# A change to a kernel

A Trainium2 kernel in Tile. Each change is traced through the code before it is run; then its result is given, and at the end why.

## The inputs

From the reference program:

~~~python
D_MODEL = 2048
BATCH = 1
SEQ = 128
DEPTH = 1
DEC_BATCH = 1
DEC_SEQ = 256
PAST_LEN = 128
GRID_W = 64
HEAD_DIM = 128
N_HEADS_A = 8
W_A = N_HEADS_A * HEAD_DIM
GROUP_DIM = 128
N_GROUPS_F = 4
W_F = N_GROUPS_F * GROUP_DIM
N_GROUPS_C = 4
W_C = N_GROUPS_C * GROUP_DIM
CHUNK = 128
MAX_WIN_R = 8
WIN_C = 16
QBLK = 128
D_FF = 4 * D_MODEL
N_MOD = 6
IN_WIDTH = 3 * W_A + W_F + 2 * W_C + 3 * D_MODEL
RMS_EPS = 1e-6
kernel_name = "hybrid_natten_fnet_gmlp_diffusion_step"
_first_inputs = setup_inputs
_narrow_inputs = setup_inputs
~~~

The reference program's inputs, by name, type and shape:

~~~text
x_prompt: float32 [1, 128, 2048]
x_sample: float32 [1, 256, 2048]
cache_k: float32 [1, 1, 128, 8, 128]
cache_v: float32 [1, 1, 128, 8, 128]
c: float32 [1, 2048]
c_ctx: float32 [2048]
w_ada: float32 [1, 2048, 12288]
b_ada: float32 [1, 12288]
g_pre_mix: float32 [1, 2048]
g_post_mix: float32 [1, 2048]
g_pre_mlp: float32 [1, 2048]
g_post_mlp: float32 [1, 2048]
w_in: float32 [1, 2048, 10752]
rpb: float32 [1, 8, 15, 31]
g_sgu: float32 [1, 4, 128]
w_spatial: float32 [1, 4, 128, 128]
b_spatial: float32 [1, 4, 128]
w_br_a: float32 [1, 1024, 2048]
w_br_f: float32 [1, 512, 2048]
w_br_c: float32 [1, 512, 2048]
w_out: float32 [1, 2048, 2048]
w_mlp1: float32 [1, 2048, 8192]
w_mlp2: float32 [1, 8192, 2048]
~~~

## The kernel

This version passes the check below. Parts that the changes do not touch are left out, as marked.

~~~python
import math
from collections import deque
from contextlib import ExitStack
import numpy as np
import concourse.bass as bass
import concourse.tile as tile
from concourse import mybir
from concourse._compat import with_exitstack
from concourse.masks import make_identity
F32 = mybir.dt.float32
F32R = mybir.dt.float32r
AF = mybir.ActivationFunctionType
ALU = mybir.AluOpType
AX = mybir.AxisListType
P = 128
D = 2048
KT = D // P
TOK = 384
NT = 3
SEG = ((0, 0, 128), (1, 128, 384))
EPS = 1e-6
NH = 8
GW = 64
WIN_C = 16
NEG = -3.0e38
OFF_Q, OFF_K, OFF_V, OFF_F, OFF_U, OFF_VG = 0, 1024, 2048, 3072, 3584, 4096
OFF_G = (4608, 4608 + 2048, 4608 + 4096)
@with_exitstack
def hybrid_layer_kernel(ctx: ExitStack, tc: tile.TileContext, I: dict, O: dict):
    nc = tc.nc
    PS = bass.MemoryType.PSUM
    cst = ctx.enter_context(tc.tile_pool(name="cst", bufs=1))
    area = ctx.enter_context(tc.tile_pool(name="area", bufs=1))
    wp = ctx.enter_context(tc.tile_pool(name="wp", bufs=3))
    tp = ctx.enter_context(tc.tile_pool(name="tp", bufs=2))
    pacc = ctx.enter_context(tc.tile_pool(name="pacc", bufs=6, space=PS))
    pmis = ctx.enter_context(tc.tile_pool(name="pmis", bufs=2, space=PS))
    dram = ctx.enter_context(tc.tile_pool(name="dram", bufs=1, space=bass.MemoryType.DRAM))
# ... lines 39 to 44 left out
    def ktv(w):
        return w.rearrange("(k p) n -> p k n", p=P)
    def acc_tile(name):
        return pacc.tile([P, 512], F32, tag="acc", name=name)
    def mis_tile(name):
        return pmis.tile([P, 512], F32, tag="mis", name=name)
    def tt(eng, out, a, b, op):
        eng.tensor_tensor(out=out, in0=a, in1=b, op=op)
    def f32(ap):
        return ap.bitcast(F32)
    def split(full, hi, lo):
        nc.scalar.copy(out=hi, in_=full)
        tt(nc.vector, lo, full, f32(hi), ALU.subtract)
    R_BUFS = 3
    H_BUFS = 4
    N_EARLY = 6
    stream = []
    state = {"done": 0, "dma": 0}
    halves = deque()
    raws = {}
    late = deque()
    urgent = deque()
    side = deque()
    delayed = []
    early = {"n": 0}
    def emit_dma(i):
        _, w, k0, nk, c0, nc_ = stream[i][:6]
        if i < early["n"]:
            raw = early_raw[i % N_EARLY]
        else:
            raw = wp.tile([P, 1024], F32, tag="raw", name=f"raw{i}", bufs=R_BUFS)
        nc.sync.dma_start(
            out=raw[:, :nk * nc_].rearrange("p (k n) -> p k n", k=nk),
            in_=ktv(w)[:, k0:k0 + nk, c0:c0 + nc_],
        )
        raws[i] = raw
    def advance():
        i = state["done"]
        if i < early["n"]:
            last_dma = min(i + N_EARLY - 1, early["n"] + R_BUFS - 1)
        else:
            last_dma = i + R_BUFS - 1
        while state["dma"] <= min(last_dma, len(stream) - 1):
            emit_dma(state["dma"])
            state["dma"] += 1
        e = stream[i]
        state["done"] += 1
        raw = raws.pop(i)
        if e[0] == "W":
            for hf in range(e[3] * e[5] // 512):
                hi = wp.tile([P, 512], F32R, tag="whi", name=f"whi{i}_{hf}", bufs=H_BUFS)
                lo = wp.tile([P, 512], F32R, tag="wlo", name=f"wlo{i}_{hf}", bufs=H_BUFS)
                split(raw[:, hf * 512:(hf + 1) * 512], hi, lo)
                halves.append((hi, lo))
        else:
            e[6](raw)
    def next_half():
        while not halves:
            advance()
        h = halves.popleft()
        while len(halves) < H_BUFS - 2 and state["done"] < len(stream):
            advance()
        return h
    def slot():
        for _ in range(1 if len(late) <= 6 else 2 if len(late) <= 12 else 3):
            if late:
                late.popleft()()
        for d in list(delayed):
            d[0] -= 1
            if d[0] <= 0:
                delayed.remove(d)
                urgent.extend(d[1])
        if urgent:
            urgent.popleft()()
        elif side:
            side.popleft()()
    def flush():
        while late:
            late.popleft()()
    def WA(w, nkt, c0):
        return [("W", w, k, 4, c0, 256) for k in range(0, nkt, 4)]
    def WB(w, k0, nkt, c0):
        return [("W", w, k, 2, c0, 512) for k in range(k0, k0 + nkt, 2)]
    ident = cst.tile([P, P], F32, name="ident")
    make_identity(nc, ident)
    ones = cst.tile([P, P], F32, name="ones")
    nc.vector.memset(ones, 1.0)
    mhalf = cst.tile([P, 16], F32, name="mhalf")
    nc.vector.memset(mhalf, -0.5)
    bT = cst.tile([P, 6, 16], F32, name="bT")
    cT = cst.tile([P, 32], F32, name="cT")
    vT = cst.tile([P, 52], F32, name="vT")
    silT = cst.tile([P, 2, 16], F32, name="silT")
    modT = cst.tile([P, 6, 2, 16], F32, name="modT")
    A1 = cst.tile([P, 2, 16], F32, name="A1")
    A2 = cst.tile([P, 2, 16], F32, name="A2")
    a1 = cst.tile([P, 2, 16], F32, name="a1")
    st = cst.tile([P, 32], F32, name="st")
    ssq3 = cst.tile([P, NT, 4], F32, name="ssq3")
# ... lines 144 to 147 left out
    def bc2(v16):
        return v16.unsqueeze(1).to_broadcast([P, 2, v16.shape[1]])
    def rsqrt_mean(out, ssq, n, count):
        nc.vector.tensor_scalar(out=out, in0=ssq, scalar1=1.0 / count, scalar2=EPS,
                                op0=ALU.mult, op1=ALU.add)
        nc.gpsimd.tensor_tensor(out=out, in0=out, in1=mhalf[:, :n], op=ALU.pow)
    def diag(dst, r):
        tt(nc.vector, dst, ident.unsqueeze(1).to_broadcast([P, NT, P]), r.unsqueeze(2).to_broadcast([P, NT, P]), ALU.mult)
    def nop():
        pass
    hA = area.tile([P, 2, 16, TOK], F32R, tag="A", name="hA")
    bx = area.tile([P, 16 * 386], F32, tag="B1", name="bx")
    er = [area.tile([P, 8 * 386], F32, tag=f"B2{c}", name=f"er{c}") for c in "ab"]
    S1 = area.tile([P, 4, 1536], F32, tag="S1", name="S1a")
    xT = area.tile([P, 16, TOK], F32, tag="S2", name="xT")
    x_nat = bx[:, 0:NT * D].rearrange("p (t d) -> p t d", t=NT)
    xn = bx[:, 0:NT * D].rearrange("p (k t) -> p k t", t=TOK)
    early_raw = [er[i // 3][:, i % 3 * 1024:(i % 3 + 1) * 1024] for i in range(N_EARLY)]
    spill = dram.tile([P, 16, TOK], F32, name="spill")
    row16 = lambda v: v.rearrange("(k p) -> k p", p=P)
    vc = tp.tile([P, P], F32, tag="ta", name="vc", bufs=1)
    vg_ = tp.tile([P, P], F32, tag="tb", name="vgains", bufs=1)
    vb = tp.tile([P, P], F32, tag="sq", name="vbias")
# ... lines 171 to 182 left out
    nc.vector.tensor_copy(out=cT, in_=pv[:, 0:32])
    nc.scalar.activation(out=silT.rearrange("p v k -> p (v k)"), in_=cT, func=AF.Sigmoid)
    tt(nc.vector, silT.rearrange("p v k -> p (v k)"), silT.rearrange("p v k -> p (v k)"), cT, ALU.mult)
    silZ = tp.tile([P, P], F32, tag="ada", name="silZ", bufs=3)
    nc.vector.memset(silZ, 0.0)
    nc.vector.tensor_copy(out=silZ[:, 0:2], in_=silT[:, :, 0])
    mods = {}
    def ada_pe(m, j, kk0):
        def run(raw):
            if (m, j) not in mods:
                mods[m, j] = mis_tile(f"sc{m}_{j}")
            ps = mods[m, j]
            for q in range(2):
                k = kk0 + q
                r = raw[:, q * 512:(q + 1) * 512]
                if k == 0:
                    nc.tensor.matmul(ps, silZ, r, start=True, stop=False)
                else:
                    g = 32 * (k % 4)
                    nc.tensor.matmul(ps[g:g + 2, :], silT[:, :, k], r, start=False, stop=k >= KT - 4)
        return run
    accs = {}
    def ada_dve(m, j, kk0, on_done, vec):
        def run(raw):
            if (m, j) not in accs:
                accs[m, j] = [tp.tile([P, 512], F32, tag="ada", name=f"ada{m}_{j}_{v}", bufs=3) for v in range(2)]
            acc = accs[m, j]
            for q in range(2):
                k = kk0 + q
                r = raw[:, q * 512:(q + 1) * 512]
                for v in range(2):
                    if k == 0:
                        nc.vector.tensor_scalar(out=acc[v], in0=r, scalar1=vec[:, v, 0:1],
                                                scalar2=None, op0=ALU.mult)
                    else:
                        nc.vector.scalar_tensor_tensor(out=acc[v], in0=r, scalar=vec[:, v, k:k + 1],
                                                       in1=acc[v], op0=ALU.mult, op1=ALU.add)
            if kk0 + 2 == KT:
                delayed.append([1, on_done()])
        return run
    def plus1_times(dst, m, g, j):
        s = slice(4 * j, 4 * j + 4)
        nc.vector.scalar_tensor_tensor(out=dst[:, :, s], in0=modT[:, m, :, s], scalar=1.0,
                                       in1=bc2(g[:, s]), op0=ALU.add, op1=ALU.mult)
# ... lines 227 to 229 left out
            def run():
                acc = accs[m, j][v]
                pr = mis_tile(f"adr{m}_{j}_{v}")
                for n in range(4):
                    nc.tensor.transpose(pr[:, n * P:(n + 1) * P], acc[:, n * P:(n + 1) * P], ident)
                dst = modT[:, m, v, s]
                nc.vector.tensor_reduce(out=dst, in_=pr.rearrange("p (n k) -> p n k", n=4), axis=AX.X, op=ALU.add)
                tt(nc.vector, dst, dst, bT[:, m, s], ALU.add)
                if v == 0:
                    return
                accs.pop((m, j))
                if m == 2:
                    tt(nc.vector, a1[:, :, s], modT[:, 2, :, s], bc2(g_post_mix[:, s]), ALU.mult)
                if m == 4:
                    plus1_times(A2, 4, g_pre_mlp, j)
# ... lines 245 to 247 left out
    def gt2_done(j):
        c = slice(512 * j, 512 * (j + 1))
        def one(v):
            def run():
                acc = accs[5, j][v]
                if "t" not in a2bc:
                    a2bc["t"] = area.tile([P, 2, D], F32, tag="a2", name="a2")
                a2 = a2bc["t"]
                if v == 0:
                    for q, src in enumerate((I["b_ada"][0:1, 5 * D + 512 * j:5 * D + 512 * (j + 1)],
                                             I["g_post_mlp"][0:1, c])):
                        a2bc[j, q] = tp.tile([P, 512], F32, tag="sq", name=f"bg{j}{q}")
                        nc.gpsimd.dma_start(out=a2bc[j, q], in_=src.to_broadcast([P, 512]))
                pr = mis_tile(f"g2_{j}_{v}")
                nc.tensor.matmul(pr, ones, acc, start=True, stop=True)
                nc.scalar.copy(out=a2[:, v, c], in_=pr)
                if v == 1:
                    accs.pop((5, j))
            return run
        def fin():
            for q, op in enumerate((ALU.add, ALU.mult)):
                tt(nc.vector, a2bc["t"][:, :, c], a2bc["t"][:, :, c],
                   a2bc[j, q].unsqueeze(1).to_broadcast([P, 2, 512]), op)
        return lambda: [one(0), one(1), nop, nop, nop, fin]
    def ADA(m, j):
        fin = gt2_done(j) if m == 5 else mod_done(m, j)
        return [("D", w_ada, k, 2, m * D + 512 * j, 512, ada_dve(m, j, k, fin, silT)) for k in range(0, KT, 2)]
    def ADA0(m, j):
        return [("D", w_ada, k, 2, m * D + 512 * j, 512, ada_pe(m, j, k)) for k in range(0, KT, 2)]
    def corr_done(name):
        def one(v):
            def run():
                dst, after = evacuated[name]
                pr = mis_tile(f"corr{name}{v}")
                nc.tensor.matmul(pr, ones, accs[name, 0][v], start=True, stop=True)
                for t in ((0,), (1, 2))[v]:
                    tt(nc.vector, dst[:, t, :], dst[:, t, :], pr, ALU.add)
                if v == 1:
                    accs.pop((name, 0))
                    after()
            return run
        return lambda: [one(0), one(1)]
    evacuated = {}
    def CORR(name, c0):
        fin = corr_done(name)
        return [("D", w_in, k, 2, c0, 512, ada_dve(name, 0, k, fin, modT[:, 0])) for k in range(0, KT, 2)]
    NJ = 3
    events = {}
    last = {}
    def early_put(pattern, w, d, done=None):
        w, d = deque(w), deque(d)
        for ch in pattern:
            if (d if ch == "s" else w):
                stream.append((d if ch == "s" else w).popleft())
                if ch == "s" and not d:
                    events[len(stream) - 1] = done
# ... lines 304 to 308 left out
    T_COLS = (OFF_Q, OFF_Q + 256, OFF_K)
# ... lines 310 to 327 left out
    for p in range(8):
        main += WA(w_out, KT, 256 * p)
    corr = deque(CORR("v0", OFF_V) + CORR("f", OFF_F))
    dl = []
    for m in (2, 4, 3):
        for j in range(4):
            dl += ADA(m, j)
    n_w = len(main) - 24
    di = 0
    for i, e in enumerate(main):
        stream.append(e)
        for _ in range(2):
            if corr:
                stream.append(corr.popleft())
        want = len(dl) * max(0, i + 1 - 8) // (n_w - 8) if i < n_w else len(dl)
        while di < want:
            stream.append(dl[di])
            di += 1
    NZ = 6
    def z_entry(k0):
        def run(raw):
            for q in range(2):
                tag, b0, nb = (("B1", 0, 6), ("B2a", 6, 3), ("B2b", 9, 3))[(k0 + q >= 6) + (k0 + q >= 9)]
                if tag not in last:
                    last[tag] = area.tile([P, 2, nb, 512], F32R, tag=tag, name=f"wz{tag}")
                k = k0 + q - b0
                last["w", k0 + q] = (last[tag][:, 0, k, :], last[tag][:, 1, k, :])
                split(raw[:, q * 512:(q + 1) * 512], *last["w", k0 + q])
        return ("D", w2, 48 + k0, 2, 1536, 512, run)
    mlp = []
# ... lines 358 to 375 left out
    dl = []
# ... lines 377 to 382 left out
    xtask = deque()
    def do_xT(k):
        def run():
            pt = acc_tile(f"pxt{k}")
            for t in range(NT):
                nc.tensor.transpose(pt[:, t * P:(t + 1) * P], x_nat[:, t, k * P:(k + 1) * P], ident)
            if k % 2:
                nc.scalar.copy(out=xT[:, k, :], in_=pt[:, :TOK])
            else:
                nc.vector.tensor_copy(out=xT[:, k, :], in_=pt[:, :TOK])
        return run
    def sq_x(t):
        def run():
            nc.scalar.activation(out=S1.rearrange("p a n -> p (a n)")[:, t * D:(t + 1) * D], in_=x_nat[:, t, :],
                                 func=AF.Square, accum_out=st[:, t:t + 1])
        return run
    def rs_bc():
        rsqrt_mean(st[:, 4:7], st[:, 0:3], 3, D)
        dg0 = tp.tile([P, NT, P], F32, tag="z", name="dg0")
        diag(dg0, st[:, 4:7])
        last["dg0"] = dg0
    def rs_bc2():
        pr0 = acc_tile("pr0")
        nc.tensor.matmul(pr0[:, :TOK], ones, last["dg0"].rearrange("p t n -> p (t n)"), start=True, stop=True)
        last["rbc"] = tp.tile([P, TOK], F32, tag="tb", name="rbc", bufs=1)
        nc.vector.tensor_copy(out=last["rbc"], in_=pr0[:, :TOK])
    def do_xn(k):
        return lambda: tt(nc.vector, xn[:, k, :], xT[:, k, :], last["rbc"], ALU.mult)
    def gains():
        pg = mis_tile("pgain")
        nc.tensor.transpose(pg[:, 0:52], vg_[0:52, :], ident[0:52, 0:52])
        nc.tensor.transpose(pg[:, 128:224], vb[0:96, :], ident[0:96, 0:96])
        nc.vector.tensor_copy(out=vT, in_=pg[:, 0:52])
        nc.vector.tensor_copy(out=bT.rearrange("p m k -> p (m k)"), in_=pg[:, 128:224])
    gains()
    for t in range(NT):
        xtask.append(sq_x(t))
        for k in range(6 * t, min(6 * t + 6, KT)):
            xtask.append(do_xT(k))
    xtask.extend([rs_bc, nop, rs_bc2])
    xtask.extend(do_xn(k) for k in range(KT))
    XT_RATE = (4, 2)
    rows = {}
    def fin_copy(m, j):
        def run():
            row = tp.tile([P, 512], F32, tag="sq", name=f"row{m}_{j}")
            nc.scalar.copy(out=row, in_=mods.pop((m, j)))
            rows[m, j] = row
        return run
    def fin_mod(m, j):
        def run():
            row = rows.pop((m, j))
            pr = mis_tile(f"fin{m}_{j}")
            for n in range(4):
                nc.tensor.transpose(pr[:, n * P:(n + 1) * P], row[:, n * P:(n + 1) * P], ident)
            s = slice(4 * j, 4 * j + 4)
            v4 = pr.rearrange("p (n g r) -> p n g r", n=4, g=4)
            for v in range(2):
                nc.vector.tensor_reduce(out=modT[:, m, v, s], in_=v4[:, :, :, v], axis=AX.X, op=ALU.add)
            tt(nc.vector, modT[:, m, :, s], modT[:, m, :, s], bc2(bT[:, m, s]), ALU.add)
            if m == 1:
                plus1_times(A1, 1, g_pre_mix, j)
        return run
    htmp = {}
    def h_hi(k, shift):
        tmp = tp.tile([P, TOK], F32, tag="z", name=f"h{k}{shift}")
        for v, lo, hi in SEG:
            a = dict(out=tmp[:, lo:hi], in0=xn[:, k, lo:hi], scalar1=A1[:, v, k:k + 1])
            if shift:
                nc.vector.tensor_scalar(scalar2=modT[:, 0, v, k:k + 1], op0=ALU.mult, op1=ALU.add, **a)
            else:
                nc.vector.tensor_scalar(scalar2=None, op0=ALU.mult, **a)
        nc.scalar.copy(out=hA[:, 0, k, :], in_=tmp)
        htmp[k] = tmp
    def h_lo(k):
        tt(nc.vector, hA[:, 1, k, :], htmp.pop(k), f32(hA[:, 0, k, :]), ALU.subtract)
    def make_h(j, shift):
        k = 4 * j
        def a():
            h_hi(k, shift)
            h_hi(k + 1, shift)
            h_lo(k)
            h_hi(k + 2, shift)
        def b():
            h_lo(k + 1)
            h_hi(k + 3, shift)
            h_lo(k + 2)
            h_lo(k + 3)
        return [a, b]
    def of(x):
        return lambda p, k: x[:, p, k, :]
    src_h = of(hA)
    def mmA(ps, half, k0, src, first, last_, width=TOK, nk=2):
        hi, lo = half
# ... lines 477 to 490 left out
    def mmB1(ps, half, k, src, t, first, last_):
        hi, lo = half
        xh = src(0, k)[:, t * P:(t + 1) * P]
        xl = src(1, k)[:, t * P:(t + 1) * P]
        nc.tensor.matmul(ps[t], xh, hi, start=first, stop=False)
        nc.tensor.matmul(ps[t], xh, lo, start=False, stop=False)
        nc.tensor.matmul(ps[t], xl, hi, start=False, stop=last_)
    def mmB(ps, half, k, src, first, last_):
        for t in range(NT):
            mmB1(ps, half, k, src, t, first, last_)
    def blockA(name, src, nkt, evac, k_off=0, width=TOK):
        ps = [acc_tile(f"{name}_{n}") for n in range(2)]
        for k in range(0, nkt, 2):
            h = next_half()
            mmA(ps, h, k_off + k, src, k == 0, k == nkt - 2, width)
            slot()
        late.extend(evac(ps))
    def blockB(name, src, nkt, evac, k_off=0):
        ps = [acc_tile(f"{name}_{t}") for t in range(NT)]
        for k in range(nkt):
            h = next_half()
            mmB(ps, h, k_off + k, src, k == 0, k == nkt - 1)
            slot()
        late.extend(evac(ps))
    def tokv(u):
        return u.rearrange("p (t n) -> p t n", t=NT)
    def featv(u):
        return u.rearrange("p (n t) -> p n t", t=TOK)
    def evac_tok(dst, after=None):
        def one(ps, t):
            def run():
                nc.scalar.copy(out=dst[:, t, :], in_=ps[t])
                if after is not None and t == NT - 1:
                    after()
            return run
        return lambda ps: [one(ps, t) for t in range(NT)]
    def evac_feat(dst, n0, scale=None):
        def one(ps, n):
            def run():
                if scale is None:
                    nc.vector.tensor_copy(out=dst[:, n0 + n, :], in_=ps[n][:, :TOK])
                else:
                    nc.scalar.activation(out=dst[:, n0 + n, :], in_=ps[n][:, :TOK], func=AF.Copy, scale=scale)
            return run
        return lambda ps: [one(ps, n) for n in range(2)]
    QS = 1.0 / math.sqrt(P)
    f_u = tokv(S1[:, 1])
    v0_u, q0_u, k0_u = tokv(S1[:, 0]), featv(S1[:, 2]), featv(S1[:, 3])
    todo = deque()
    work = deque()
    early_ps = {}
    def run_w0(b, k):
        if k == 0:
            early_ps["w", b] = [acc_tile(f"w0_{b}_{t}") for t in range(NT)]
        for kk in range(k, k + 2):
            mmB(early_ps["w", b], halves.popleft(), kk, src_h, kk == 0, kk == KT - 1)
        if k == KT - 2:
            for f in evac_tok((v0_u, f_u)[b])(early_ps["w", b]):
                f()
    def run_t(j, p):
        if j == 0:
            early_ps["t", p] = [acc_tile(f"t{p}_{n}") for n in range(2)]
        ps = early_ps["t", p]
        for k in (4 * j, 4 * j + 2):
            mmA(ps, halves.popleft(), k, src_h, k == 0, k == KT - 2)
        if j == 3:
            for f in (evac_feat(q0_u, 2 * p, QS) if p < 2 else evac_feat(k0_u, 0))(ps):
                f()
    for j in range(4):
        work.extend((run_w0, b, k) for b in range(2) for k in (4 * j, 4 * j + 2))
    for j in range(4):
        work.extend((run_t, j, p) for p in range(NJ))
    def run_work():
        f, *a = work.popleft()
        f(*a)
    for i in range(early["n"]):
        is_w = stream[i][0] == "W"
        advance()
        if is_w and len(halves) > 2:
            run_work()
        for _ in range(XT_RATE[min(i // 8, 1)]):
            if xtask:
                xtask.popleft()()
        if todo:
            todo.popleft()()
        if i in events:
            m, j = events[i]
            fin_copy(m, j)()
            todo.append(fin_mod(m, j))
            todo.extend(make_h(j, m == 0))
            if i == 7:
                while todo:
                    todo.popleft()()
    run_work()
    for k in range(0, KT, 4):
        nc.sync.dma_start(out=spill[:, k:k + 4, :], in_=xT[:, k:k + 4, :])
    S2 = area.tile([P, 4, 1536], F32, tag="S2", name="S2a")
    oA = area.tile([P, 2, 8, 386], F32R, tag="B1", name="oA")
    oF = area.tile([P, 2, 4, 386], F32R, tag="B2a", name="oF")
    at = area.tile([P, 4096], F32, tag="a2", name="att")
    at2 = area.tile([P, 8 * 386], F32, tag="B2b", name="att2")
# ... lines 592 to 601 left out
    def put_v(g):
        def run():
            v_ready[g] = True
            nc.gpsimd.dma_start(out=new_v[:, 512 * g:512 * (g + 1)], in_=v_u[g][:, 0, :])
        return run
# ... lines 607 to 625 left out
    toep = dram.tile([NH, 7, GW, GW], F32, name="toep")
    def do_ck(g):
        def run():
            pc = mis_tile(f"pck{g}")
            for h in range(4):
                nc.tensor.transpose(pc[:, h * P:(h + 1) * P], ckn[:, (4 * g + h) * P:(4 * g + h + 1) * P], ident)
            nc.vector.tensor_copy(out=ckT[:, 4 * g:4 * g + 4, :].rearrange("p h s -> p (h s)"), in_=pc)
        return run
    for h in range(NH):
        nc.gpsimd.dma_start(out=toep[h], in_=bass.AP(rpb.tensor, rpb.offset + h * 465 + 4 * 31 + 15,
                                                     [[31, 7], [-1, GW], [1, GW]]))
    for b in bias_t:
        nc.gpsimd.memset(b[:, 0:P], 0.0)
        nc.gpsimd.memset(b[:, 512:640], 0.0)
    def load_bias(h):
        b = bias_t[h % 2][:, P:512]
        for r in range(2):
            nc.gpsimd.dma_start(out=b[r * GW:(r + 1) * GW].rearrange("p (a c) -> p a c", a=6),
                                in_=toep[h, 1 - r:7 - r].rearrange("a p c -> p a c"))
        b3 = b.rearrange("p (a c) -> p a c", a=6)
        tt(nc.gpsimd, b3, b3, mask.unsqueeze(1).to_broadcast([P, 6, GW]), ALU.add)
    def put_o(po, dst, k):
        nc.scalar.copy(out=dst[:, 0, k, 0:TOK], in_=po)
        tt(nc.vector, dst[:, 1, k, 0:TOK], po, f32(dst[:, 0, k, 0:TOK]), ALU.subtract)
    heads = {}
    ft = S2[:, 3, 0:768].rearrange("p (a n) -> p a n", a=2)
    load_bias(0)
    load_bias(1)
    def four1(g):
        def run():
            assert f_ready
            c = slice(g * P, (g + 1) * P)
            pp = mis_tile(f"fp{g}")
            ps = mis_tile(f"fs{g}")
            nc.tensor.matmul(pp[:, 0:256], f_u[:, 0, c], dftp, start=True, stop=True)
            for j in range(2):
                nc.tensor.matmul(ps, f_u[:, 1 + j, c], dft[:, j, :], start=j == 0, stop=j == 1)
            heads["f", g] = (pp, ps)
        return run
    def four2(g):
        def run():
            pp, ps = heads.pop(("f", g))
            nc.vector.tensor_copy(out=ft[:, :, 0:P], in_=pp[:, 0:256].rearrange("p (a n) -> p a n", a=2))
            nc.scalar.copy(out=ft[:, :, P:TOK], in_=ps.rearrange("p (a n) -> p a n", a=2))
        return run
    def four3(g):
        def run():
            po = mis_tile(f"fo{g}")
            for j in range(2):
                nc.tensor.matmul(po[:, :TOK], dftc[:, j, :], ft[:, j, :], start=j == 0, stop=j == 1)
            heads["f", g] = po
        return run
    def four4(g):
        return lambda: put_o(heads.pop(("f", g))[:, :TOK], oF, g)
    side.extend([nop, nop, nop, nop, do_ck(0), do_ck(1)])
    def att_s(h):
        g, hh = divmod(h, 4)
        def run():
            assert k_ready[g]
            qh, kh = q_u[g][:, hh, :], k_u[g][:, hh, :]
            p0 = mis_tile(f"s0_{h}")
            p1 = mis_tile(f"s1_{h}")
            for qt, pp, win, ctx_ in ((0, p0, 0, 256), (1, p1, P, 0)):
                lq = qh[:, P * (qt + 1):P * (qt + 2)]
                nc.tensor.matmul(pp[:, win:win + 256], lq, kh[:, P:TOK], start=True, stop=True)
                nc.tensor.matmul(pp[:, ctx_:ctx_ + P], lq, ckT[:, h, :], start=True, stop=True)
                if qt == 0:
                    nc.tensor.matmul(p0[:, TOK:512], qh[:, 0:P], kh[:, 0:P], start=True, stop=True)
            heads[h] = (p0, p1)
        return run
    def att_max(h):
        def run():
            p0, p1 = heads.pop(h)
            s0 = tp.tile([P, 512], F32, tag="sq", name=f"s0_{h}")
            s1 = tp.tile([P, TOK], F32, tag="ta", name=f"s1_{h}", bufs=1)
            n = tp.tile([P, 12], F32, tag="n", name=f"n_{h}", bufs=2)
            bt = bias_t[h % 2]
            nc.scalar.copy(out=s0[:, TOK:512], in_=p0[:, TOK:512])
            tt(nc.vector, s0[:, :TOK], p0[:, :TOK], bt[:, 256:640], ALU.add)
            tt(nc.vector, s1, p1[:, :TOK], bt[:, 0:TOK], ALU.add)
            parts = (s0[:, :TOK], s1, s0[:, TOK:512])
            for i, s in enumerate(parts):
                nc.vector.tensor_reduce(out=n[:, i:i + 1], in_=s, axis=AX.X, op=ALU.max, negate=True)
            heads[h] = (s0, s1, parts, n)
            if h + 2 < NH:
                load_bias(h + 2)
        return run
    def att_exp(h):
        def run():
            _, _, parts, n = heads[h]
            for i, s in enumerate(parts):
                nc.scalar.activation(out=s, in_=s, func=AF.Exp, bias=n[:, i:i + 1], accum_out=n[:, 4 + i:5 + i])
        return run
    def att_norm(h):
        def run():
            _, _, parts, n = heads[h]
            nc.vector.reciprocal(out=n[:, 8:11], in_=n[:, 4:7])
            for i, s in enumerate(parts):
                nc.vector.tensor_scalar(out=s, in0=s, scalar1=n[:, 8 + i:9 + i], scalar2=None, op0=ALU.mult)
        return run
    def att_t(h):
        def run():
            s0, s1, _, _ = heads.pop(h)
            pa = mis_tile(f"pa{h}")
            pb = mis_tile(f"pb{h}")
            for kt in range(4):
                nc.tensor.transpose(pa[:, kt * P:(kt + 1) * P], s0[:, kt * P:(kt + 1) * P], ident)
            for kt in range(3):
                c1 = (kt + 1) % 3 * P
                nc.tensor.transpose(pb[:, kt * P:(kt + 1) * P], s1[:, c1:c1 + P], ident)
            heads[h] = (pa, pb)
        return run
    def att_p(h):
        def run():
            pa, pb = heads.pop(h)
            nc.vector.tensor_copy(out=pt[:, :, 0:P], in_=pa.rearrange("p (k q) -> p k q", k=4))
            nc.scalar.copy(out=pt[:, 0:3, P:256], in_=pb[:, :TOK].rearrange("p (k q) -> p k q", k=3))
        return run
    def att_o(h):
        g, hh = divmod(h, 4)
        def run():
            assert v_ready[g]
            po = mis_tile(f"po{h}")
            c = slice(hh * P, (hh + 1) * P)
            nc.tensor.matmul(po[:, 0:P], v_u[g][:, 0, c], pt[:, 3, 0:P], start=True, stop=True)
            nc.tensor.matmul(po[:, P:TOK], v_u[g][:, 1, c], pt[:, 0, :], start=True, stop=False)
            nc.tensor.matmul(po[:, P:TOK], v_u[g][:, 2, c], pt[:, 1, :], start=False, stop=False)
            nc.tensor.matmul(po[:, P:TOK], cv[:, h * P:(h + 1) * P], pt[:, 2, :], start=False, stop=True)
            heads[h] = po
        return run
    def att_w(h):
        return lambda: put_o(heads.pop(h)[:, :TOK], oA, h)
    def put_k(g):
        def run():
            pk = mis_tile(f"pk{g}")
            for hh in range(4):
                nc.tensor.transpose(pk[:, hh * P:(hh + 1) * P], k_u[g][:, hh, 0:P], ident)
            kn = tp.tile([P, 512], F32, tag="sq", name=f"kn{g}")
            nc.scalar.copy(out=kn, in_=pk)
            nc.gpsimd.dma_start(out=new_k[:, 512 * g:512 * (g + 1)], in_=kn)
        return run
    def queue_attention(g):
        k_ready[g] = True
        side.append(put_k(g))
        for h in range(4 * g, 4 * g + 4):
            side.extend([att_s(h), att_max(h), att_exp(h), att_norm(h), att_t(h), att_p(h), att_o(h), att_w(h)])
    def queue_fourier():
        for g in range(4):
            side.extend([four1(g), four2(g), four3(g), four4(g)])
    blockA("k01", src_h, KT, evac_feat(k_u[0], 2))
    late.append(lambda: queue_attention(0))
    late.append(queue_fourier)
    for i in range(2):
        blockA(f"q1{i}", src_h, KT, evac_feat(q_u[1], 2 * i, QS))
    for i in range(2):
        blockA(f"k1{i}", src_h, KT, evac_feat(k_u[1], 2 * i))
    late.append(lambda: queue_attention(1))
    blockB("v1", src_h, KT, evac_tok(v_u[1], put_v(1)))
    blockB("vg", src_h, KT, evac_tok(vg_u))
    for i in range(2):
        blockA(f"u{i}", src_h, KT, evac_feat(u_u, 2 * i))
    flush()
    gt = {}
    def gate_setup():
        gt["o"] = area.tile([P, 2, 4, 386], F32R, tag="B2b", name="oC")
        nc.gpsimd.dma_start(out=wsn, in_=I["w_spatial"][0].rearrange("g p q -> p g q"))
        nc.gpsimd.dma_start(out=bsp.rearrange("p g n -> p (g n)"),
                            in_=I["b_spatial"].rearrange("o g n -> o (g n)").to_broadcast([P, 512]))
    wsT = S2[:, 1, 0:512].rearrange("p (g n) -> p g n", g=4)
# ... lines 795 to 797 left out
    def do_ws():
        pw = mis_tile("pw")
        for g in range(4):
            nc.tensor.transpose(pw[:, g * P:(g + 1) * P], wsn[:, g, :], ident)
        nc.vector.tensor_copy(out=wsT.rearrange("p g n -> p (g n)"), in_=pw)
    def gelu():
        for t in range(NT):
            nc.scalar.activation(out=vg_u[:, t, :], in_=vg_u[:, t, :], func=AF.Gelu)
        for n in range(4):
            nc.scalar.activation(out=u_u[:, n, :], in_=u_u[:, n, :], func=AF.Gelu)
    def v_ssq(t):
        def run():
            nc.scalar.activation(out=gct, in_=vg_u[:, t, :], func=AF.Square)
            nc.vector.tensor_reduce(out=st[:, 4 * t:4 * t + 4], in_=gct.rearrange("p (g d) -> p g d", g=4),
                                    axis=AX.X, op=ALU.add)
        return run
    def v_rs():
        rsqrt_mean(st[:, 12:24], st[:, 0:12], 12, P)
    def v_norm(t):
        def run():
            v3 = vg_u[:, t, :].rearrange("p (g d) -> p g d", g=4)
            tt(nc.vector, v3, v3, st[:, 12 + 4 * t:16 + 4 * t].unsqueeze(2).to_broadcast([P, 4, P]), ALU.mult)
        return run
    def gate1(g):
        def run():
            pg = mis_tile(f"pg{g}")
            for t in range(NT):
                nc.tensor.matmul(pg[:, t * P:(t + 1) * P], vg_u[:, t, g * P:(g + 1) * P], wsT[:, g, :],
                                 start=True, stop=True)
            heads["g", g] = pg
        return run
    def gate2(g):
        def run():
            pg = heads.pop(("g", g))
            tmp = gct[:, 0:TOK]
            nc.vector.scalar_tensor_tensor(out=tmp.rearrange("p (t n) -> p t n", t=NT),
                                           in0=pg[:, :TOK].rearrange("p (t n) -> p t n", t=NT),
                                           scalar=g_sgu[:, g:g + 1],
                                           in1=bsp[:, g, :].unsqueeze(1).to_broadcast([P, NT, P]),
                                           op0=ALU.mult, op1=ALU.add)
            tt(nc.vector, tmp, tmp, u_u[:, g, :], ALU.mult)
            split(tmp, gt["o"][:, 0, g, 0:TOK], gt["o"][:, 1, g, 0:TOK])
        return run
# ... lines 841 to 847 left out
    SIG = (("ta", 1), ("tb", 1)), (("z", 2), ("z", 2)), (("sq", 2), ("sq", 2))
    def sig_evac(gi):
        def one(ps, n):
            def run():
                tag, bufs = SIG[gi][n]
                s = tp.tile([P, TOK], F32, tag=tag, name=f"sig{gi}{n}", bufs=bufs)
                nc.scalar.activation(out=s, in_=ps[n][:, :TOK], func=AF.Sigmoid)
                sigs[gi, n] = s
            return run
        return lambda ps: [one(ps, n) for n in range(2)]
    def br_evac(p, gi):
        def mul(ps, n):
            def run():
                s = sigs[gi, n]
                tt(nc.vector, s, ps[n][:, :TOK], s, ALU.mult)
                if gi:
                    tt(nc.gpsimd, sigs[0, n], sigs[0, n], s, ALU.add)
            return run
        def hi(n):
            return lambda: nc.scalar.copy(out=mt[0][:, 2 * p + n, :], in_=sigs[0, n])
        def lo(n):
            return lambda: tt(nc.vector, mt[1][:, 2 * p + n, :], sigs[0, n], f32(mt[0][:, 2 * p + n, :]), ALU.subtract)
        def tasks(ps):
            t = [mul(ps, n) for n in range(2)]
            if gi == 2:
                t += [nop, hi(0), both(lo(0), hi(1)), lo(1)]
            return t
        return tasks
    def both(a, b):
        def run():
            a()
            b()
        return run
    for p in range(8):
        for gi in range(3):
            blockA(f"g{gi}_{p}", src_h, KT, sig_evac(gi))
        for gi, (nk, off) in enumerate(((8, 0), (4, 8), (4, 12))):
            if p == 0 and gi == 2:
                while side:
                    side.popleft()()
                mt[0] = area.tile([P, 16, TOK], F32R, tag="S2", name="mH")
                mt[1] = area.tile([P, 16, TOK], F32R, tag="S1", name="mL")
            blockA(f"b{gi}_{p}", src_o, nk, br_evac(p, gi), k_off=off)
    yx = area.tile([P, 2, 16, TOK], F32, tag="A", name="yx")
    ya = yx[:, 0]
    xr = yx[:, 1]
    for k in range(0, KT, 2):
        side.extend([nop] * 5)
        side.append(lambda k=k: nc.sync.dma_start(out=xr[:, k:k + 2, :], in_=spill[:, k:k + 2, :]))
    ysum = {}
    def y_sq(p, ps, n):
        def run():
            k = 2 * p + n
            if k == 0:
                ysum["t"] = tp.tile([P, TOK], F32, tag="ta", name="sqa", bufs=1)
                nc.scalar.activation(out=ysum["t"], in_=ps[n][:, :TOK], func=AF.Square)
            else:
                sq = tp.tile([P, TOK], F32, tag="sq", name=f"ysq{k}")
                nc.scalar.activation(out=sq, in_=ps[n][:, :TOK], func=AF.Square)
                tt(nc.vector, ysum["t"], ysum["t"], sq, ALU.add)
        return run
    def y_sc(p, ps, n):
        def run():
            k = 2 * p + n
            for v, lo, hi in SEG:
                nc.vector.tensor_scalar(out=ya[:, k, lo:hi], in0=ps[n][:, lo:hi], scalar1=a1[:, v, k:k + 1],
                                        scalar2=None, op0=ALU.mult)
        return run
    def y_evac(p):
        return lambda ps: [f(p, ps, n) for f in (y_sq, y_sc) for n in range(2)]
# ... lines 918 to 921 left out
    def rstd_bc1(ssq_tile, name):
        pc = mis_tile(f"{name}c")
        for t in range(NT):
            nc.tensor.matmul(pc[:, t:t + 1], ssq_tile[:, t * P:(t + 1) * P], ones[:, 0:1], start=True, stop=True)
        rsqrt_mean(st[:, 0:3], pc[:, 0:3], 3, D)
        dg = tp.tile([P, NT, P], F32, tag="z", name=f"{name}d")
        diag(dg, st[:, 0:3])
        return dg
    def rstd_bc2(dg, name):
        pb = mis_tile(f"{name}b")
        nc.tensor.matmul(pb[:, :TOK], ones, dg.rearrange("p t n -> p (t n)"), start=True, stop=True)
        return pb
# ... lines 934 to 939 left out
    h2t = [area.tile([P, 2, 8, 386], F32R, tag="B1", name="h2a"),
           area.tile([P, 2, 4, 386], F32R, tag="B2a", name="h2b"),
           area.tile([P, 2, 4, 386], F32R, tag="B2b", name="h2c")]
    def src_h2(p, k):
        return h2t[0][:, p, k, :] if k < 8 else h2t[k // 4 - 1][:, p, k % 4, :]
    sq2 = tp.tile([P, TOK], F32, tag="ta", name="sq2", bufs=1)
    for hb, b0, nb in ((h2t[0], 0, 8), (h2t[1], 8, 4), (h2t[2], 12, 4)):
        sh2 = modT[:, 3, :, b0:b0 + nb].rearrange("p v k -> p k v")
        nc.scalar.copy(out=hb[:, 0, :, TOK:386], in_=sh2)
        tt(nc.vector, hb[:, 1, :, TOK:386], sh2, f32(hb[:, 0, :, TOK:386]), ALU.subtract)
    xT2 = area.tile([P, 16, TOK], F32, tag="S1", name="xT2")
    def x2_a(k):
        tt(nc.vector, ya[:, k, :], ya[:, k, :], r1[:, :TOK], ALU.mult)
        tt(nc.vector, xT2[:, k, :], xr[:, k, :], ya[:, k, :], ALU.add)
    def x2_b(k):
        for v, lo, hi in SEG:
            nc.scalar.activation(out=src_h2(0, k)[:, lo:hi], in_=xT2[:, k, lo:hi], func=AF.Copy, scale=A2[:, v, k:k + 1])
    def x2_c(k):
        for v, lo, hi in SEG:
            nc.vector.scalar_tensor_tensor(out=src_h2(1, k)[:, lo:hi], in0=xT2[:, k, lo:hi], scalar=A2[:, v, k:k + 1],
                                           in1=f32(src_h2(0, k)[:, lo:hi]), op0=ALU.mult, op1=ALU.subtract)
    def x2_d(k):
        if k == 0:
            nc.scalar.activation(out=sq2, in_=xT2[:, k, :], func=AF.Square)
        else:
            sq = tp.tile([P, TOK], F32, tag="z", name=f"xsq{k}")
            nc.scalar.activation(out=sq, in_=xT2[:, k, :], func=AF.Square)
            tt(nc.gpsimd, sq2, sq2, sq, ALU.add)
    accn = area.tile([P, NT, D], F32, tag="S2", name="accn")
    def ff_evac(p):
        def fin(ps):
            z, sb = {}, {}
            def t1(n):
                z[n] = tp.tile([P, TOK], F32, tag="z", name=f"z{p}{n}")
                sb[n] = tp.tile([P, 2], F32, tag="sb", name=f"sb{p}{n}")
                tt(nc.vector, z[n], ps[n][:, :TOK], r2, ALU.mult)
                nc.scalar.copy(out=sb[n], in_=ps[n][:, TOK:386])
            def t2(n):
                for v, lo, hi in SEG:
                    nc.scalar.activation(out=z[n][:, lo:hi], in_=z[n][:, lo:hi], func=AF.Relu, bias=sb[n][:, v:v + 1])
            def t3(n):
                nc.scalar.activation(out=ff[:, 0, 2 * p + n, :], in_=z[n], func=AF.Square)
                tt(nc.vector, z[n], z[n], z[n], ALU.mult)
            def t4(n):
                tt(nc.vector, ff[:, 1, 2 * p + n, :], z[n], f32(ff[:, 0, 2 * p + n, :]), ALU.subtract)
# ... lines 985 to 987 left out
    def do_x2(k):
        def run():
            pt_ = mis_tile(f"px2{k}")
            for t in range(NT):
                nc.tensor.transpose(pt_[:, t * P:(t + 1) * P], xT2[:, k, t * P:(t + 1) * P], ident)
            nc.scalar.copy(out=xT2[:, k, :], in_=pt_[:, :TOK])
        return run
    def w2_evac(qd, n):
        c = slice(512 * n, 512 * (n + 1))
        def one(ps, t):
            def run():
                dst = accn[:, t, c]
                if qd == 0:
                    nc.scalar.copy(out=dst, in_=ps[t])
                else:
                    tt(nc.vector, dst, ps[t], dst, ALU.add)
                if qd == 3:
                    nc.scalar.activation(out=ps[t], in_=dst, func=AF.Square, accum_out=ssq3[:, t, n:n + 1])
                    if n < 3:
                        tt(nc.vector, dst, dst, a2bc["t"][:, min(t, 1), c], ALU.mult)
            return run
        return lambda ps: [one(ps, t) for t in range(NT)]
    ps0 = [[acc_tile(f"m0{p}_{n}") for n in range(2)] for p in range(NJ)]
    def x2_run(**ks):
        for f, k in ks.items():
            if k < KT:
                dict(a=x2_a, b=x2_b, c=x2_c)[f](k)
# ... lines 1015 to 1030 left out
    ff = area.tile([P, 2, 16, TOK], F32R, tag="A", name="ff")
    src_f = of(ff)
    r2 = tp.tile([P, TOK], F32, tag="tb", name="r2", bufs=1)
# ... lines 1034 to 1038 left out
    side.extend(do_x2(k) for k in range(KT))
# ... lines 1040 to 1053 left out
    outs = (O["y_prompt"][0], O["y_sample"][0, 0:P], O["y_sample"][0, P:2 * P])
    for t in range(NT):
        w2_evac(3, 3)(ps3)[t]()
        y3 = tp.tile([P, 512], F32, tag="sq", name=f"y3_{t}")
# ... lines 1058 to 1067 left out
_INS = ["x_prompt", "x_sample", "cache_k", "cache_v", "c", "c_ctx", "w_ada", "b_ada", "g_pre_mix", "g_post_mix",
        "g_pre_mlp", "g_post_mlp", "w_in", "rpb", "g_sgu", "w_spatial", "b_spatial", "w_br_a", "w_br_f", "w_br_c",
        "w_out", "w_mlp1", "w_mlp2"]
_OUTS = [("y_prompt", (1, 128, 2048)), ("y_sample", (1, 256, 2048)),
         ("new_k", (1, 1, 128, 8, 128)), ("new_v", (1, 1, 128, 8, 128))]
def _constants():
    def dft(n):
        i = np.arange(n)
        a = 2.0 * np.pi * ((i[:, None] * i[None, :]) % n) / n
        return np.cos(a) / np.sqrt(n), np.sin(a) / np.sqrt(n)
# ... lines 1078 to 1088 left out
def kernel(**inputs):
# ... lines 1090 to 1092 left out
    arrays, I, O = {}, {}, {}
    given = {name: np.ascontiguousarray(inputs[name]) for name in _INS}
    given.update(_constants())
    for name, a in given.items():
        arrays[f"in_{name}_dram"] = a
        I[name] = nc.dram_tensor(f"in_{name}_dram", a.shape, mybir.dt.from_np(a.dtype), kind="ExternalInput").ap()
    for name, shape in _OUTS:
        O[name] = nc.dram_tensor(f"out_{name}_dram", shape, F32, kind="ExternalOutput").ap()
# ... lines 1101 to 1106 left out
~~~

## The check

Each version is built for the chip and then run in the instruction-level simulator with its race detector on. The run must end, and the outputs must be finite and agree with the reference within bounds. A version can fail by a data race, a semaphore race, a deadlock, NaN or inf, wrong values, a read of memory that it has not written, or a refusal by the build. The simulator fills memory that was never written with NaN and refuses most reads of bytes that still belong to an earlier tile. Tile gives a tile its slot at its first write; tiles of one tag take their slots in the order in which the code first writes them, while other ready work may be reordered; a deadlock over slots is found when the kernel is built.

## Change 1, to the kernel above

~~~diff
--- before.py
+++ after.py
@@ -67,6 +67,8 @@
     side = deque()
     delayed = []
     early = {"n": 0}
+    heads = {}
+    soft = {}
     def emit_dma(i):
         _, w, k0, nk, c0, nc_ = stream[i][:6]
         if i < early["n"]:
@@ -114,7 +116,7 @@
             if d[0] <= 0:
                 delayed.remove(d)
                 urgent.extend(d[1])
-        if urgent:
+        if urgent and not heads:
             urgent.popleft()()
         elif side:
             side.popleft()()
@@ -183,23 +185,19 @@
     nc.vector.tensor_copy(out=cT, in_=pv[:, 0:32])
     nc.scalar.activation(out=silT.rearrange("p v k -> p (v k)"), in_=cT, func=AF.Sigmoid)
     tt(nc.vector, silT.rearrange("p v k -> p (v k)"), silT.rearrange("p v k -> p (v k)"), cT, ALU.mult)
-    silZ = tp.tile([P, P], F32, tag="ada", name="silZ", bufs=3)
-    nc.vector.memset(silZ, 0.0)
-    nc.vector.tensor_copy(out=silZ[:, 0:2], in_=silT[:, :, 0])
     mods = {}
+    ZERO_ENG = nc.vector
     def ada_pe(m, j, kk0):
         def run(raw):
             if (m, j) not in mods:
                 mods[m, j] = mis_tile(f"sc{m}_{j}")
+                ZERO_ENG.memset(mods[m, j], 0.0)
             ps = mods[m, j]
             for q in range(2):
                 k = kk0 + q
                 r = raw[:, q * 512:(q + 1) * 512]
-                if k == 0:
-                    nc.tensor.matmul(ps, silZ, r, start=True, stop=False)
-                else:
-                    g = 32 * (k % 4)
-                    nc.tensor.matmul(ps[g:g + 2, :], silT[:, :, k], r, start=False, stop=k >= KT - 4)
+                g = 32 * (k % 4)
+                nc.tensor.matmul(ps[g:g + 2, :], silT[:, :, k], r, start=k < 4, stop=k >= KT - 4)
         return run
     accs = {}
     def ada_dve(m, j, kk0, on_done, vec):
@@ -336,10 +334,9 @@
     di = 0
     for i, e in enumerate(main):
         stream.append(e)
-        for _ in range(2):
-            if corr:
-                stream.append(corr.popleft())
-        want = len(dl) * max(0, i + 1 - 8) // (n_w - 8) if i < n_w else len(dl)
+        if corr:
+            stream.append(corr.popleft())
+        want = len(dl) * max(0, i + 1 - 16) // (n_w - 16) if i < n_w else len(dl)
         while di < want:
             stream.append(dl[di])
             di += 1
@@ -406,8 +403,6 @@
         nc.tensor.matmul(pr0[:, :TOK], ones, last["dg0"].rearrange("p t n -> p (t n)"), start=True, stop=True)
         last["rbc"] = tp.tile([P, TOK], F32, tag="tb", name="rbc", bufs=1)
         nc.vector.tensor_copy(out=last["rbc"], in_=pr0[:, :TOK])
-    def do_xn(k):
-        return lambda: tt(nc.vector, xn[:, k, :], xT[:, k, :], last["rbc"], ALU.mult)
     def gains():
         pg = mis_tile("pgain")
         nc.tensor.transpose(pg[:, 0:52], vg_[0:52, :], ident[0:52, 0:52])
@@ -415,13 +410,12 @@
         nc.vector.tensor_copy(out=vT, in_=pg[:, 0:52])
         nc.vector.tensor_copy(out=bT.rearrange("p m k -> p (m k)"), in_=pg[:, 128:224])
     gains()
-    for t in range(NT):
-        xtask.append(sq_x(t))
-        for k in range(6 * t, min(6 * t + 6, KT)):
-            xtask.append(do_xT(k))
-    xtask.extend([rs_bc, nop, rs_bc2])
-    xtask.extend(do_xn(k) for k in range(KT))
-    XT_RATE = (4, 2)
+    xtask.extend(sq_x(t) for t in range(NT))
+    xtask.extend(do_xT(k) for k in range(5))
+    xtask.append(rs_bc)
+    xtask.extend(do_xT(k) for k in range(5, 10))
+    xtask.append(rs_bc2)
+    xtask.extend(do_xT(k) for k in range(10, KT))
     rows = {}
     def fin_copy(m, j):
         def run():
@@ -445,15 +439,19 @@
         return run
     htmp = {}
     def h_hi(k, shift):
-        tmp = tp.tile([P, TOK], F32, tag="z", name=f"h{k}{shift}")
+        hx = xn[:, k, :]
+        if shift:
+            htmp[k] = tp.tile([P, TOK], F32, tag="z", name=f"h{k}")
+        else:
+            htmp[k] = hx
         for v, lo, hi in SEG:
-            a = dict(out=tmp[:, lo:hi], in0=xn[:, k, lo:hi], scalar1=A1[:, v, k:k + 1])
             if shift:
-                nc.vector.tensor_scalar(scalar2=modT[:, 0, v, k:k + 1], op0=ALU.mult, op1=ALU.add, **a)
+                nc.vector.tensor_scalar(out=htmp[k][:, lo:hi], in0=hx[:, lo:hi], scalar1=modT[:, 0, v, k:k + 1],
+                                        scalar2=None, op0=ALU.add)
             else:
-                nc.vector.tensor_scalar(scalar2=None, op0=ALU.mult, **a)
-        nc.scalar.copy(out=hA[:, 0, k, :], in_=tmp)
-        htmp[k] = tmp
+                nc.vector.scalar_tensor_tensor(out=hx[:, lo:hi], in0=xT[:, k, lo:hi], scalar=A1[:, v, k:k + 1],
+                                               in1=last["rbc"][:, lo:hi], op0=ALU.mult, op1=ALU.mult)
+        nc.scalar.copy(out=hA[:, 0, k, :], in_=htmp[k])
     def h_lo(k):
         tt(nc.vector, hA[:, 1, k, :], htmp.pop(k), f32(hA[:, 0, k, :]), ALU.subtract)
     def make_h(j, shift):
@@ -568,19 +566,19 @@
         advance()
         if is_w and len(halves) > 2:
             run_work()
-        for _ in range(XT_RATE[min(i // 8, 1)]):
+        for _ in range(3):
             if xtask:
                 xtask.popleft()()
-        if todo:
+        if todo and not i == 8:
             todo.popleft()()
+        if i == 8:
+            while todo:
+                todo.popleft()()
         if i in events:
             m, j = events[i]
             fin_copy(m, j)()
             todo.append(fin_mod(m, j))
             todo.extend(make_h(j, m == 0))
-            if i == 7:
-                while todo:
-                    todo.popleft()()
     run_work()
     for k in range(0, KT, 4):
         nc.sync.dma_start(out=spill[:, k:k + 4, :], in_=xT[:, k:k + 4, :])
@@ -644,10 +642,15 @@
                                 in_=toep[h, 1 - r:7 - r].rearrange("a p c -> p a c"))
         b3 = b.rearrange("p (a c) -> p a c", a=6)
         tt(nc.gpsimd, b3, b3, mask.unsqueeze(1).to_broadcast([P, 6, GW]), ALU.add)
+    progress = []
+    def both(a, b):
+        def run():
+            a()
+            b()
+        return run
     def put_o(po, dst, k):
         nc.scalar.copy(out=dst[:, 0, k, 0:TOK], in_=po)
         tt(nc.vector, dst[:, 1, k, 0:TOK], po, f32(dst[:, 0, k, 0:TOK]), ALU.subtract)
-    heads = {}
     ft = S2[:, 3, 0:768].rearrange("p (a n) -> p a n", a=2)
     load_bias(0)
     load_bias(1)
@@ -677,7 +680,7 @@
         return run
     def four4(g):
         return lambda: put_o(heads.pop(("f", g))[:, :TOK], oF, g)
-    side.extend([nop, nop, nop, nop, do_ck(0), do_ck(1)])
+    side.extend([nop] * 4 + [do_ck(0), do_ck(1)] + [nop] * 8)
     def att_s(h):
         g, hh = divmod(h, 4)
         def run():
@@ -706,26 +709,26 @@
             parts = (s0[:, :TOK], s1, s0[:, TOK:512])
             for i, s in enumerate(parts):
                 nc.vector.tensor_reduce(out=n[:, i:i + 1], in_=s, axis=AX.X, op=ALU.max, negate=True)
-            heads[h] = (s0, s1, parts, n)
+            soft[h] = (s0, s1, parts, n)
             if h + 2 < NH:
                 load_bias(h + 2)
         return run
     def att_exp(h):
         def run():
-            _, _, parts, n = heads[h]
+            _, _, parts, n = soft[h]
             for i, s in enumerate(parts):
                 nc.scalar.activation(out=s, in_=s, func=AF.Exp, bias=n[:, i:i + 1], accum_out=n[:, 4 + i:5 + i])
         return run
     def att_norm(h):
         def run():
-            _, _, parts, n = heads[h]
+            _, _, parts, n = soft[h]
             nc.vector.reciprocal(out=n[:, 8:11], in_=n[:, 4:7])
             for i, s in enumerate(parts):
                 nc.vector.tensor_scalar(out=s, in0=s, scalar1=n[:, 8 + i:9 + i], scalar2=None, op0=ALU.mult)
         return run
     def att_t(h):
         def run():
-            s0, s1, _, _ = heads.pop(h)
+            s0, s1, _, _ = soft.pop(h)
             pa = mis_tile(f"pa{h}")
             pb = mis_tile(f"pb{h}")
             for kt in range(4):
@@ -768,13 +771,17 @@
         k_ready[g] = True
         side.append(put_k(g))
         for h in range(4 * g, 4 * g + 4):
-            side.extend([att_s(h), att_max(h), att_exp(h), att_norm(h), att_t(h), att_p(h), att_o(h), att_w(h)])
-    def queue_fourier():
-        for g in range(4):
-            side.extend([four1(g), four2(g), four3(g), four4(g)])
+            t = [att_s(h), att_max(h), att_exp(h), att_norm(h), att_t(h), att_p(h), att_o(h), att_w(h)]
+            f = h - 2
+            if 0 <= f < 4:
+                for i, fn in ((2, four1), (3, four2), (6, four3), (7, four4)):
+                    t[i] = both(t[i], fn(f))
+            if h == 6:
+                side.append(lambda: progress.append("fourier"))
+            side.extend(t)
+        side.append(lambda: progress.append(f"att{g}"))
     blockA("k01", src_h, KT, evac_feat(k_u[0], 2))
     late.append(lambda: queue_attention(0))
-    late.append(queue_fourier)
     for i in range(2):
         blockA(f"q1{i}", src_h, KT, evac_feat(q_u[1], 2 * i, QS))
     for i in range(2):
@@ -782,6 +789,8 @@
     late.append(lambda: queue_attention(1))
     blockB("v1", src_h, KT, evac_tok(v_u[1], put_v(1)))
     blockB("vg", src_h, KT, evac_tok(vg_u))
+    assert "fourier" in progress
+    assert "att0" in progress
     for i in range(2):
         blockA(f"u{i}", src_h, KT, evac_feat(u_u, 2 * i))
     flush()
@@ -873,15 +882,11 @@
                 t += [nop, hi(0), both(lo(0), hi(1)), lo(1)]
             return t
         return tasks
-    def both(a, b):
-        def run():
-            a()
-            b()
-        return run
     for p in range(8):
         for gi in range(3):
             blockA(f"g{gi}_{p}", src_h, KT, sig_evac(gi))
         for gi, (nk, off) in enumerate(((8, 0), (4, 8), (4, 12))):
+            assert "att1" in progress
             if p == 0 and gi == 2:
                 while side:
                     side.popleft()()
~~~

### Trace

1. The hunks, in order.
- `heads = {}` moves to the top and `soft = {}` is new there. `slot()` pops `urgent` only when `heads` is empty.
- `silZ` (tag `ada`) goes. `ada_pe` zeroes its PSUM tile with a DVE memset and gives `start=k < 4` on `ps[g:g+2]`.
- The main stream carries one `corr` entry per main entry, and `dl` starts at 16.
- `do_xn` goes. `xtask` is reordered, and three tasks run per trip.
- `h_hi` builds the unshifted h in `xn` from `xT`, `A1` and `rbc`, and the shifted h from `xn`.
- The `todo` drain moves from i = 7 to i = 8.
- `both` moves up and `progress` is new. `side` gets eight more nops.
- Softmax state moves to `soft`. Fourier tasks are fused into heads 2 to 5.
- Asserts on `progress` are added.

2. `ada_pe`: do four starts in one bank destroy each other? k = 0,1,2,3 give g = 0,32,64,96, each with `start=True` on two rows. The Trainium skill's PSUM page says that a first matmul clears the bank only over the 32-partition quadrants it writes. k = 1 therefore leaves quadrant 0 alone. k = 4 (g = 0, start False) finds quadrant 0's bits set and adds; k = 12 to 15 stop the four sums. Closed.

3. Rows 2 to 31 of each quadrant: `fin_copy` reads all of `ps`. `ZERO_ENG.memset(mods[m, j], 0.0)` writes all 128 rows in F32 before the first matmul. The bits play no part in that read. The memset and the matmuls touch one tile, so the dependency is tracked. `fin_mod` reads r = 0 and 1 of each g and sums four quadrants, so each k is counted once. VectorE may write 4-byte PSUM elements. Closed.

4. Early order: does `xn` overwrite `x_nat`, since both view `bx`? `xtask` holds 3 + 5 + 1 + 5 + 1 + 6 = 21 tasks, three per trip, so it is empty after i = 6. `rs_bc2` is the fifteenth task, at i = 4. The first h work follows the first event, which the old `if i == 7` places at i = 7, and is drained at i = 8. The last `x_nat` read and the `rbc` write therefore both precede the first `xn` write. Tracking on `bx` orders them across engines.

5. Is the drain at i = 8 too late for `run_w0`? The first eight entries are needed for the event at 7, so a W entry can come no earlier than 8. There `len(halves)` is 2 and `> 2` fails. The first `run_work` is at i = 9 or later, after `hA` for k = 0..3. Later j use one task per trip as before: fin_mod, a, b.

6. `h_hi` arithmetic. The old form was `xT*rbc*A1` (+ shift). The new unshifted form is `(xT * A1) * rbc` into `xn`; the shifted form adds `modT[:, 0]` to that stored product. These agree. The m = 1 pass writes each `xn[k]` before the m = 0 pass reads it, because the shift must follow the unshifted `run_w0` use. `xT` is only read, so the spill stays right. `z` has two buffers: in `a()`, `h_lo(k)` comes before the third `h_hi`, so no slot cycle. `rbc` holds tag `tb`, whose next printed user is a `sig` tile much later.

7. Slot count for the main stream. A main entry gives two halves. At slot 2n+1 the corr/dl entries behind main n are run, as well as main n+1. The v0 correction ends at corr 7, slot 15. `side` has 4 + 2 + 8 = 14 items, gone at slot 14. Slots 15 and 16 run `one(0)` and `one(1)` of v0. `queue_attention(0)` leaves `late` at slot 11. `put_k(0)` is slot 17, head 0 is 18 to 25; `att_o(0)` at 24 comes after v0's `after()` at 16. What `after` is for v0 and f is set in lines left out.

8. f: corr 15 is reached at slot 31. Head 1 did `att_t` at 30, so `heads` is not empty and slot 31 runs `att_p(1)`. Slots 32 and 33 run f's two corrections. Then `att_o(1)` is 34, `att_w(1)` is 35, head 2 starts at 36, and `four1(0)` is at 38. `assert f_ready` is met if `after` sets it.

9. Can `urgent` starve, or `heads` stay full? `att_max` pops `heads[h]` into `soft`; `att_p` and `att_w` pop; `four2` and `four4` pop. Each filled state is emptied by the very next side task, so the hold lasts one slot.

10. `mis` has two buffers. `att_s` uses two, released by `att_max`. `att_exp`+`four1` uses two, released with `four2`. `att_t` uses two. `att_o`+`four3` uses one each, released by `att_w`+`four4`. The new guard stops an urgent task from asking for a third while they are held. No cycle.

11. `ada`, three buffers. The f accumulators start at slot 17, after v0's readers at 15 and 16. ADA(2,0) starts behind main 17, slot 35, after 33. Its eighth entry: 96*14//164 = 8 at i = 29 (n_w = 204 - 24 = 180), slot 59. ADA(2,1) starts behind i = 31, slot 63.

12. Assert `"att0"`, `"fourier"` after vg: slots are 8 + 16 + 16 + 16 + 16 = 72. Heads 2 and 3 take 36 to 51, the `att0` mark 52, `put_k(1)` 53. `queue_attention(1)` came at slot 43. Head 4 starts at 54; `att_p(4)` is at 59 because `heads` is full, and the ADA tasks take 60 and 61. `att_o(4)` is at 62; v1's evacuation sets `v_ready[1]` at 59. Head 5 is 64 to 71. The `fourier` mark is slot 72, exactly in time. This takes `mod_done` to give two tasks; its return line is left out, and the printed `one` with v = 0, 1 fits two. A third would raise the assert.

13. Assert `"att1"`: heads 6 and 7 plus the mark need 17 slots, plus two urgent at about 87, giving about 91. The gate blocks start after 88 and the assert is met first at 112. Closed.

14. Names: `both` is defined before `queue_attention` and `br_evac`; `soft` is popped in `att_t`; no printed line still uses `do_xn`, `XT_RATE` or `queue_fourier`. The `vg` and `u` evacuations come after the asserted marks, so attention and Fourier inputs they may replace have been read in program order. `ft` is written by `four2(f)`, read by `four3(f)`, before `four2(f+1)`.

15. Weighing. No certain fault appears. The tightest place is the `fourier` assert with zero slots to spare, dependent on a left-out line. The riskiest new access is the four-start accumulation over memset rows, closed by the quadrant-wide clear and `start=k < 4`. The forecast is a pass.

Verdict before the run: it passes the check (chance of passing: 80 in 100).

### Result

The version passed the check.

## Why change 1 passed

A near version was refused by the build:

~~~text
ValueError: I-133 (InstMemset): outs[0], tensor 'sc1_0_132', is in PSUM, which the Pool engine (nc.gpsimd) cannot read or write, and the compiler refuses it. Issue this instruction on nc.vector or nc.scalar, or give it a tensor in SBUF
  line 1107, in kernel: hybrid_layer_kernel(tc, I, O)
  line 564, in hybrid_layer_kernel: advance()
  line 100, in advance: e[6](raw)
  line 192, in run: ZERO_ENG.memset(mods[m, j], 0.0)
~~~

From that version to this one:

~~~diff
--- before.py
+++ after.py
@@ -68,4 +68,6 @@
     delayed = []
     early = {"n": 0}
+    heads = {}
+    soft = {}
     def emit_dma(i):
         _, w, k0, nk, c0, nc_ = stream[i][:6]
@@ -115,5 +117,5 @@
                 delayed.remove(d)
                 urgent.extend(d[1])
-        if urgent:
+        if urgent and not heads:
             urgent.popleft()()
         elif side:
@@ -185,5 +187,5 @@
     tt(nc.vector, silT.rearrange("p v k -> p (v k)"), silT.rearrange("p v k -> p (v k)"), cT, ALU.mult)
     mods = {}
-    ZERO_ENG = nc.gpsimd
+    ZERO_ENG = nc.vector
     def ada_pe(m, j, kk0):
         def run(raw):
@@ -650,5 +652,4 @@
         nc.scalar.copy(out=dst[:, 0, k, 0:TOK], in_=po)
         tt(nc.vector, dst[:, 1, k, 0:TOK], po, f32(dst[:, 0, k, 0:TOK]), ALU.subtract)
-    heads = {}
     ft = S2[:, 3, 0:768].rearrange("p (a n) -> p a n", a=2)
     load_bias(0)
@@ -709,5 +710,5 @@
             for i, s in enumerate(parts):
                 nc.vector.tensor_reduce(out=n[:, i:i + 1], in_=s, axis=AX.X, op=ALU.max, negate=True)
-            heads[h] = (s0, s1, parts, n)
+            soft[h] = (s0, s1, parts, n)
             if h + 2 < NH:
                 load_bias(h + 2)
@@ -715,5 +716,5 @@
     def att_exp(h):
         def run():
-            _, _, parts, n = heads[h]
+            _, _, parts, n = soft[h]
             for i, s in enumerate(parts):
                 nc.scalar.activation(out=s, in_=s, func=AF.Exp, bias=n[:, i:i + 1], accum_out=n[:, 4 + i:5 + i])
@@ -721,5 +722,5 @@
     def att_norm(h):
         def run():
-            _, _, parts, n = heads[h]
+            _, _, parts, n = soft[h]
             nc.vector.reciprocal(out=n[:, 8:11], in_=n[:, 4:7])
             for i, s in enumerate(parts):
@@ -728,5 +729,5 @@
     def att_t(h):
         def run():
-            s0, s1, _, _ = heads.pop(h)
+            s0, s1, _, _ = soft.pop(h)
             pa = mis_tile(f"pa{h}")
             pb = mis_tile(f"pb{h}")
~~~

The easiest place to break is the new zeroing of the sum tile in `ada_pe`. `mods[m, j]` comes from `mis_tile`, hence from `pmis` with `space=PS`. `ZERO_ENG = nc.vector` keeps `ZERO_ENG.memset(mods[m, j], 0.0)` legal. The PSUM page gives GpSimd no access and lets VectorE write 4-byte dtypes; the tile is F32.

The near version had `ZERO_ENG = nc.gpsimd`. The build refused `I-133 (InstMemset)` on `'sc1_0_132'`, naming the Pool engine and PSUM. Message and page agree, and this line is the one that decides it. The old kernel needed no memset: its k = 0 matmul with `silZ` wrote all 128 rows.

The memset defines the rows that the two-row matmuls leave out and `fin_copy` reads. The sums hold because `start=k < 4` falls on g = 0, 32, 64, 96, one quadrant each. The PSUM page limits the clearing of bits to the written quadrants, so no start wipes another sum. The simulator's pass agrees with this; the chip was not run.

The near build stopped at the memset, so its run says nothing about `urgent and not heads` or the `heads`/`soft` split.

The trace in hindsight. The forecast was right. Steps 2 and 3 decided it: one start per quadrant, and a DVE memset of F32 PSUM covering the rows that the matmuls skip. The recounts hold: 21 `xtask` entries, `rs_bc2` at i = 4, n_w = 180, 72 slots up to the assert, and the `fourier` mark at slot 72. Steps 5, 7, 8, 11 and 12 rested partly on left-out lines (the early order, `after`, the main list, `mod_done`). The pass settles the doubt of step 12, since both asserts after `vg` held, and it bears out step 10's finding of no slot cycle in `mis`. Step 3 could have said outright that the memset's engine is what must not be GpSimd.

To carry over. When a full-tile matmul is replaced by a memset plus matmuls on a few rows, check that the memset's engine may write PSUM, that it covers every row read later that the matmuls skip, and that no two groups open at once start in the same bank and quadrant.
